# A change to a kernel

A Trainium2 kernel in Tile. Each change is traced through the code before it is run; then its result is given, and at the end why.

## The inputs

From the reference program:

~~~python
D_MODEL = 2048
BATCH = 1
SEQ = 512
DEPTH = 1
CHUNK = 64
Q_BLOCK = 128
D_SSM = D_MODEL // 2
SSD_HEADDIM = 64
SSD_HEADS = D_SSM // SSD_HEADDIM
SSD_GROUPS = 2
SSD_STATE = 128
SSD_CONV = 4
SSD_CONV_DIM = D_SSM + 2 * SSD_GROUPS * SSD_STATE
MLA_V = 128
MLA_HEADS = (D_MODEL - D_SSM) // MLA_V
MLA_NOPE = 128
MLA_ROPE = 64
MLA_Q_RANK = 512
MLA_KV_RANK = 256
ROPE_THETA = 10000.0
D_IN_PROJ = D_SSM + SSD_CONV_DIM + SSD_HEADS + MLA_Q_RANK + MLA_KV_RANK + MLA_ROPE
D_FF = 5632
FFN_CONV = 3
PLE_DIM = 256
NORM_EPS = 1e-6
kernel_name = "hybrid_ssd_mla_convffn_ple_block"
~~~

The reference program's inputs, by name, type and shape:

~~~text
x: float32 [1, 512, 2048]
p: float32 [1, 1, 512, 256]
positions: int32 [1, 512]
mix_norm_w: float32 [1, 2048]
w_in: float32 [1, 2048, 3408]
conv_w: float32 [1, 4, 1536]
conv_b: float32 [1, 1536]
dt_bias: float32 [1, 16]
a_log: float32 [1, 16]
d_skip: float32 [1, 16]
ssd_norm_w: float32 [1, 1024]
q_a_norm_w: float32 [1, 512]
w_q_b: float32 [1, 512, 1536]
kv_a_norm_w: float32 [1, 256]
w_kv_b: float32 [1, 256, 2048]
w_out: float32 [1, 2048, 2048]
ffn_norm_w: float32 [1, 2048]
w_ffn_up: float32 [1, 2048, 11264]
ffn_conv_w: float32 [1, 3, 11264]
ffn_conv_b: float32 [1, 11264]
w_ffn_down: float32 [1, 5632, 2048]
ple_norm_w: float32 [1, 2048]
w_ple_gate: float32 [1, 2048, 2048]
b_ple_gate: float32 [1, 2048]
w_ple_proj: float32 [1, 256, 2048]
ple_post_norm_w: float32 [1, 2048]
final_norm_w: float32 [2048]
~~~

## The kernel

This version passes the check below. Parts that the changes do not touch are left out, as marked.

~~~python
import math
from contextlib import ExitStack
import concourse.bass as bass
import concourse.tile as tile
from concourse import mybir
from concourse._compat import with_exitstack
F32 = mybir.dt.float32
F32R = mybir.dt.float32r
F16 = mybir.dt.float16
BF16 = mybir.dt.bfloat16
F8 = mybir.dt.float8e4
I32 = mybir.dt.int32
AF = mybir.ActivationFunctionType
ALU = mybir.AluOpType
AX = mybir.AxisListType
P = 128
S = 512
NT = S // P
DM = 2048
KT = DM // P
D_SSM = 1024
NH = 16
HD = 64
CH = 64
NST = 128
QR = 512
KVR = 256
MH = 8
NOPE = 128
ROPE = 64
VD = 128
DFF = 5632
PLE = 256
EPS = 1e-6
SCALE = 1.0 / math.sqrt(NOPE + ROPE)
BIG = 3.0e38
EXPO = 0x7F800000
XMAX = 45.26
PI = 3.1415925
RND = 12582912.0
# ... lines 41 to 46 left out
_LAYOUT = [
# ... lines 48 to 53 left out
_OFF = {}
# ... lines 55 to 58 left out
NCONST = _o
NEARLY = 128 + 16 + 4
@with_exitstack
def block_kernel(ctx, tc, ins, out, dbg=None, stop=None):
    nc = tc.nc
    PS = bass.MemoryType.PSUM
# ... lines 65 to 68 left out
    cpool = ctx.enter_context(tc.tile_pool(name="cpool", bufs=1))
    small = ctx.enter_context(tc.tile_pool(name="small", bufs=1))
    wpool = ctx.enter_context(tc.tile_pool(name="wpool", bufs=1))
    spool = ctx.enter_context(tc.tile_pool(name="spool", bufs=57))
    dpool = ctx.enter_context(tc.tile_pool(name="dpool", bufs=1, space=bass.MemoryType.DRAM))
    ph1, php = ctx.enter_context(ExitStack()), ctx.enter_context(ExitStack())
    banks = [php.enter_context(tc.tile_pool(name="psum", bufs=8, space=PS))]
    cnt = [0]
    def nm(s):
        cnt[0] += 1
        return f"{s}_{cnt[0]}"
    def slot(name, dt=F32, shape=(512,)):
        return spool.tile([P, *shape], dt, tag="s", name=nm(name))
    def bank(name):
        return banks[0].tile([P, 512], F32, tag="ps", name=nm(name))
    def tiny(name, w=4, bufs=6):
        return small.tile([P, w], F32, tag=f"t{w}_{bufs}", name=nm(name), bufs=bufs)
    def D(name, ap):
        if dbg is not None:
            dbg(nc, name, ap)
    cst = cpool.tile([P, NCONST], F32, name="cst")
    nc.scalar.dma_start(cst[:, :NEARLY], consts[:, :NEARLY])
    def C(name, a=0, b=None):
        o, w = _OFF[name]
        return cst[:, o + a:o + (w if b is None else b)]
    ident = C("ident")
    onesr = cpool.tile([P, P], F32R, name="onesr")
    nc.vector.memset(onesr.bitcast(F32), 1.0)
    ones = onesr.bitcast(F32)
    def shaped(t, shape):
        if len(shape) == 2:
            return t[:, :shape[0] * shape[1]].rearrange("p (a b) -> p a b", a=shape[0])
        return t[:, :shape[0]]
    def wload(src, shape):
        raw = wpool.tile([P, 1024], F32, tag="raw", name=nm("raw"), bufs=6)
        v = shaped(raw, shape)
        nc.sync.dma_start(v, src)
        return v
    def wparts(shape):
        hi = wpool.tile([P, 1024], F32R, tag="hi", name=nm("whi"), bufs=3)
        lo = wpool.tile([P, 1024], F32R, tag="lo", name=nm("wlo"), bufs=3)
        return shaped(hi, shape), shaped(lo, shape)
    def wsplit(src, shape):
        raw = wload(src, shape)
        hi, lo = wparts(shape)
        nc.scalar.copy(hi, raw)
        nc.vector.tensor_tensor(lo, raw, hi.bitcast(F32), ALU.subtract)
        return hi, lo
    def wunit(w, k0, nk, c0, ncol):
        return wsplit(w[k0 * P:(k0 + nk) * P, c0:c0 + ncol].rearrange("(k p) c -> p k c", p=P),
                      (nk, ncol))
    class Stream:
        def __init__(self, specs):
            self.specs, self.i = specs, 0
            self.nxt = wunit(*specs[0])
        def get(self):
            cur = self.nxt
            self.i += 1
            self.nxt = wunit(*self.specs[self.i]) if self.i < len(self.specs) else None
            return cur
    def acc3(ps, a, b, first, last):
        nc.tensor.matmul(ps, a[0], b[0], start=first, stop=False)
        nc.tensor.matmul(ps, a[0], b[1], start=False, stop=False)
        nc.tensor.matmul(ps, a[1], b[0], start=False, stop=last)
    def cols(w, k, m):
        return w[0][:, k, m * P:(m + 1) * P], w[1][:, k, m * P:(m + 1) * P]
    def split(src, name, new=None):
        hi = (new or slot)(name + "h", F32R)
        lo = (new or slot)(name + "l", F32R)
        nc.scalar.copy(hi, src)
        nc.vector.tensor_tensor(lo, src, hi.bitcast(F32), ALU.subtract)
        return hi, lo
    def split_gain(src, g, name):
        hi = slot(name + "h", F32R)
        lo = slot(name + "l", F32R)
        nc.scalar.activation(hi, src, AF.Copy, scale=g)
        nc.vector.scalar_tensor_tensor(lo, src, g, hi.bitcast(F32), ALU.mult, ALU.subtract)
        return hi, lo
    class SumSq:
        def __init__(self, name):
            self.name, self.n, self.acc, self.last = name, 0, None, None
        def add(self, src, apart=False):
            sq = slot(self.name + "sq")
            nc.scalar.activation(sq, src, AF.Square)
            if self.n == 0:
                self.acc = sq
            elif apart:
                self.last = sq
            else:
                nc.gpsimd.tensor_tensor(self.acc, self.acc, sq, ALU.add)
            self.n += 1
        def tok(self, dim):
            ps = bank(self.name + "ss")
            for t in range(NT):
                vs = [self.acc] if self.last is None else [self.acc, self.last]
                for i, v in enumerate(vs):
                    nc.tensor.matmul(ps[:, t:t + 1], v[:, t * P:(t + 1) * P], ones[:, 0:1],
                                     start=i == 0, stop=i == len(vs) - 1)
            ms = tiny("ms")
            nc.vector.tensor_scalar(ms, ps[:, :NT], 1.0 / dim, EPS, ALU.mult, ALU.add)
            self.rt = tiny("rt")
            nc.gpsimd.tensor_tensor(self.rt, ms, C("mhalf"), ALU.pow)
            return self.rt
        def diag(self):
            hi = small.tile([P, NT], F32R, tag="rth", name=nm("rth"), bufs=2)
            lo = tiny("rtl")
            nc.vector.tensor_copy(hi, self.rt)
            nc.vector.tensor_tensor(lo, self.rt, hi.bitcast(F32), ALU.subtract)
            self.dg = []
            for v in (hi.bitcast(F32), lo):
                d = slot("dg", F32R)
                nc.vector.tensor_tensor(d.rearrange("p (t q) -> p t q", t=NT),
                                        ident.unsqueeze(1).to_broadcast([P, NT, P]),
                                        v.unsqueeze(2).to_broadcast([P, NT, P]), ALU.mult)
                self.dg.append(d)
        def bcast(self):
            pb = bank(self.name + "bc")
            for i in range(2):
                nc.tensor.matmul(pb, onesr, self.dg[i], start=i == 0, stop=i == 1)
            rb = slot(self.name + "rb")
            nc.scalar.copy(rb, pb)
            return rb
    onesb = cpool.tile([P, P], BF16, name="onesb")
    nc.vector.memset(onesb, 1.0)
    junk = cpool.tile([P, 1024], F8, name="junk")
    ncol = [0]
    def scale_sum(st16, *more):
        if len(banks) == 1:
            b, o = bank("tot"), 0
        else:
            b, o = banks[1], ncol[0]
            ncol[0] += 1 + len(more)
        for i, v in enumerate((st16, *more)):
            nc.tensor.matmul(b[:, o + i:o + i + 1], onesb, v, start=True, stop=True)
        return [b[:, o + i:o + i + 1] for i in range(1 + len(more))]
    def scale_of(tot, f):
        t = small.tile([P, 1], F32, tag="sct", name=nm("sct"), bufs=4)
        p = small.tile([P, 1], F32, tag="scp", name=nm("scp"), bufs=12)
        q = small.tile([P, 1], F32, tag="scq", name=nm("scq"), bufs=8)
        nc.vector.tensor_scalar(t, tot, f, 1e-30, ALU.mult, ALU.max)
        nc.vector.tensor_scalar(p.bitcast(I32), t.bitcast(I32), EXPO, None, ALU.bitwise_and)
        nc.vector.tensor_scalar(q.bitcast(I32), t.bitcast(I32), EXPO, EXPO, ALU.bitwise_and, ALU.bitwise_xor)
        return p, q
    def stat16(st):
        s16 = small.tile([P, 1], BF16, tag="st16", name=nm("st16"), bufs=4)
        with nc.allow_low_precision("a bound, used for a power of two"):
            nc.vector.reduce_sum(s16, st, AX.X)
        return s16
    def pair16(src, q, new=None):
        w = src.shape[1]
        t = slot("h16", F16, (2, 512))
        nc.scalar.activation(t[:, 0], src, AF.Copy, scale=q)
        nc.vector.scalar_tensor_tensor(t[:, 1], src, q, t[:, 0], ALU.mult, ALU.subtract)
        return t[:, 0], t[:, 1]
    def drive(main, filler):
        debt = 0.0
        for wait in main:
            debt += wait
            while debt > 0.0 and filler is not None:
                d = next(filler, None)
                if d is None:
                    filler = None
                else:
                    debt -= d
    xd = dpool.tile([KT, P, S], F32, name="xd")
    ext = ph1.enter_context(tc.tile_pool(name="ext1", bufs=1))
    def eslot(name, dt=F32):
        return ext.tile([P, 512], dt, tag="e", name=nm(name), bufs=8)
    xg = []
    n0 = SumSq("n0")
    idle = slot("idle", mybir.dt.bfloat16)
    nc.vector.memset(idle, 0.0)
    nc.scalar.activation(slot("idle")[:, :8], idle[:, :8], AF.Copy, scale=0.0)
    pwarm = bank("warm")
    for _ in range(8):
        nc.tensor.matmul(pwarm, idle[:, :P], idle, start=True, stop=True)
    psA = [bank(f"pa{m}") for m in range(7)]
    wA = []
    xr = [None]
    def prep_x(kt):
        if kt == 0:
            xr[0] = shaped(wpool.tile([P, 1024], F32, tag="raw", name=nm("raw"), bufs=6), (NT, 256))
            for i in range(2):
                nc.sync.dma_start(xr[0][:, :, i * P:(i + 1) * P],
                                  x[:, i * P:(i + 1) * P].rearrange("(t p) f -> p t f", p=P))
        elif kt % 2 == 0:
            xr[0] = wload(x[:, kt * P:(kt + 2) * P].rearrange("(t p) f -> p t f", p=P), (NT, 256))
        pt = bank("xt")
        for t in range(NT):
            nc.tensor.transpose(pt[:, t * P:(t + 1) * P], xr[0][:, t, (kt % 2) * P:(kt % 2 + 1) * P], ident)
        xg.append(split_gain(pt, C("mixg", kt, kt + 1), "xg"))
        xt = slot("xt")
        nc.vector.tensor_copy(xt, pt)
        nc.gpsimd.dma_start(xd[kt], xt)
        n0.add(xt)
    def prep_w(kt):
        raw = wload(w_in[kt * P:(kt + 1) * P, 2560:3408], (848,))
        hi, lo = wparts((848,))
        for a, b, o in (((0, 256, 16), (256, 832, 16)) if kt == 0 else ((0, 832, 16),)) + ((832, 848, -832),):
            nc.scalar.copy(hi[:, a:b], raw[:, a + o:b + o])
            nc.vector.tensor_tensor(lo[:, a:b], raw[:, a + o:b + o], hi[:, a:b].bitcast(F32), ALU.subtract)
        wA.append((hi, lo))
    lead = 3
    nx = nw = 0
    for kt in range(KT):
        while nx < min(KT, kt + 1 + min(lead, kt + 1)):
            prep_x(nx)
            nx += 1
        while nw < min(KT, kt + 2):
            prep_w(nw)
            nw += 1
        if kt == 3:
            nc.sync.dma_start(cst[:, NEARLY:], consts[:, NEARLY:])
        if kt == KT - 1:
            n0.tok(DM)
            n0.diag()
        hi, lo = wA[kt]
        for m in range(7):
            if kt == KT - 1 and m == 5:
                rb0 = n0.bcast()
            c0, c1 = m * P, min(848, (m + 1) * P)
            acc3(psA[m][:c1 - c0], (hi[:, c0:c1], lo[:, c0:c1]), xg[kt], kt == 0, kt == KT - 1)
# ... lines 291 to 294 left out
    for m in range(6):
        t = slot("qa")
        nc.vector.tensor_tensor(t, psA[m], rb0, ALU.mult)
        (qa if m < 4 else kva).append(t)
        (nq if m < 4 else nk).add(t)
    kd = slot("kd")
# ... lines 301 to 331 left out
    xs = ext.tile([P, 8, S], F32, tag="big", name="xs", bufs=1)
# ... lines 333 to 399 left out
    def rotate(dst, src, rows, co, si):
        tmp = slot("rt")
        for b0 in range(0, rows, 64):
            nc.vector.tensor_tensor(tmp[b0:b0 + 32], src[b0 + 32:b0 + 64], si[b0 + 32:b0 + 64], ALU.mult)
            nc.vector.tensor_tensor(tmp[b0 + 32:b0 + 64], src[b0:b0 + 32], si[b0:b0 + 32], ALU.mult)
        nc.vector.tensor_tensor(dst[:rows], src[:rows], co[:rows], ALU.mult)
        nc.vector.tensor_tensor(dst[:rows], dst[:rows], tmp[:rows], ALU.add)
    A = {}
# ... lines 408 to 430 left out
    def mla_split():
        A["kg"] = [split_gain(kva[j], C("kvag", j, j + 1), "kg") for j in range(2)]
        yield 0.0
        A["qg"] = [split_gain(qa[j], C("qag", j, j + 1), "qg") for j in range(4)]
        yield 3.0
# ... lines 436 to 441 left out
    dtt = small.tile([P, 4, 64], F32, name="dtt")
    cda = small.tile([P, 8, 16], F32, name="cda")
    dtt = small.tile([P, NT, 64], F32, name="dtt")
    cda = small.tile([P, NT, 16], F32, name="cda")
    adh = small.tile([P, NT, 16], F32R, name="adh")
    adl = small.tile([P, NT, 16], F32, name="adl")
    strictr = cpool.tile([P, P], F32R, name="strictr")
# ... lines 449 to 462 left out
    def h3(t, h=8):
        return t.rearrange("p (h d) -> p h d", h=h)
    def ssd_group(g):
        G = {}
# ... lines 467 to 469 left out
        def seg_a(q):
# ... lines 471 to 476 left out
            for hh in range(2):
                for i, part in enumerate((adh.bitcast(F32), adl)):
# ... lines 479 to 481 left out
                    eng.tensor_tensor(h3(t, 4), part[:, q, h0:h0 + 4].unsqueeze(2).to_broadcast([P, 4, P]),
                                      C("tri").unsqueeze(1).to_broadcast([P, 4, P]), ALU.mult)
                    v["rh"].append(t)
            px = bank("px")
            for j in range(4):
# ... lines 487 to 492 left out
            bt = v["bt"] = small.tile([P, P], F32, tag="bt", name=nm("bt"), bufs=2)
            nc.scalar.copy(bt, pb[:, :P])
            cbm = v["cbm"] = small.tile([P, P], F32, tag="cbm", name=nm("cbm"), bufs=2)
            nc.vector.tensor_tensor(cbm, pb[:, P:2 * P], C("tri"), ALU.mult)
        def seg_b(q):
# ... lines 498 to 501 left out
            for hh in range(2):
# ... lines 503 to 511 left out
                nc.vector.tensor_tensor(h3(el, 4), h3(el, 4), v["cbm"].unsqueeze(1).to_broadcast([P, 4, P]),
                                        ALU.mult)
                v["el"].append(el)
            if q > 0:
                pe = bank("pe")
# ... lines 517 to 603 left out
    def mla_weights(hp):
        wq = []
        for u in range(2):
# ... lines 607 to 609 left out
            for a, b, w, o in ((0, 256, 128, 0), (256, 384, 64, 128)):
                for k in range(2):
# ... lines 612 to 615 left out
                    nc.vector.tensor_tensor(lv, rv, hv.bitcast(F32), ALU.subtract)
            wq.append((hi, lo))
        return wq
    def mla_pair(hp):
        qn, kn, kf, qf, qst = [], [], [], [], []
        wkv = wunit(w_kv_b, 0, 2, hp * 512, 512)
        for m in range(2):
# ... lines 623 to 626 left out
            nc.vector.tensor_tensor(t, ps, rk, ALU.mult)
            kf.append(t)
            kn.append(split(t, "kn"))
        wq = mla_weights(hp)
        for m in range(3):
# ... lines 632 to 637 left out
            else:
                rotate(t, ps, 128, cosq, sinq)
            qf.append(t)
            if m < 2:
                qn.append(split(t, "qn"))
                continue
            for i in range(2):
# ... lines 645 to 647 left out
                nc.vector.tensor_tensor(st_[o], t[r], st_[r].bitcast(F32), ALU.subtract)
                qst.append(st_)
        wv = [t.rearrange("p k (h c) -> p k h c", h=2)[:, :, :, P:] for t in wkv]
        vh, vl = eslot("vh", F32R), eslot("vl", F32R)
# ... lines 652 to 654 left out
        for t in range(NT):
# ... lines 656 to 660 left out
            if t < 3:
# ... lines 662 to 664 left out
                nc.vector.scalar_tensor_tensor(lo, ps, rkt, hi.bitcast(F32), ALU.mult, ALU.subtract)
                vp.append((hi, lo))
            else:
                nc.scalar.activation(vf[:, :256], ps, AF.Copy, scale=rkt)
                vp.append(vf[:, :256])
        if hp == 0:
            D("qn", qf[0])
# ... lines 672 to 702 left out
        def transposes(i):
            for kb in range(NT):
# ... lines 705 to 713 left out
                else:
                    pf = small.tile([P, P], F32, tag="pf", name=nm("pf"), bufs=2)
                    nc.scalar.copy(pf, pt[:, cs])
                    pt_parts[i, kb] = pf
        def values(i):
# ... lines 719 to 729 left out
            if j == 0:
                ym[0] = ext.tile([P, 8, S], F32R, tag="big", name="ymh", bufs=1)
# ... lines 732 to 764 left out
    def w_out_specs(half):
        return [(w_out, half * 8 + u * 4, 4, cu * 256, 256) for cu in range(8) for u in range(2)]
    pnd = dpool.tile([NT, 4, P, 512], F32, name="pnd")
    prs = small.tile([P, NT], F32, name="prs")
    class Proj:
        def __init__(self):
            praw = wload(p.rearrange("(t p) f -> p t f", p=P), (NT, 256))
            self.pp = []
            for k in range(2):
                pt = bank("ppt")
                for t in range(NT):
                    nc.tensor.transpose(pt[:, t * P:(t + 1) * P], praw[:, t, k * P:(k + 1) * P], ident)
                self.pp.append(split(pt, "pT"))
            self.raw, self.w = [], []
        def load(self, nb):
            self.raw.append(wload(w_proj[:, nb * 512:(nb + 1) * 512].rearrange("(k p) c -> p k c", p=P), (2, 512)))
        def split(self, nb):
            hi, lo = wparts((2, 512))
            nc.scalar.copy(hi, self.raw[nb])
            nc.vector.tensor_tensor(lo, self.raw[nb], hi.bitcast(F32), ALU.subtract)
            self.w.append((hi, lo))
        def mm(self, nb, *ts):
            w = self.w[nb]
            for t in ts:
                a = slice(t * P, (t + 1) * P)
                ps = bank("pp")
                for k in range(2):
                    acc3(ps, (self.pp[k][0][:, a], self.pp[k][1][:, a]), (w[0][:, k], w[1][:, k]),
                         k == 0, k == 1)
                pr = slot("prj")
                nc.scalar.copy(pr, ps)
                nc.gpsimd.dma_start(pnd[t, nb], pr)
    pss = small.tile([P, NT, 4], F32, name="pss")
    pload = {}
    def proj_load(t, nb, new):
        pload[t, nb] = new("prj")
        nc.sync.dma_start(pload[t, nb], pnd[t, nb])
    def proj_square(t, nb):
        nc.scalar.activation(junk[:, :512], pload[t, nb], AF.Square, accum_out=pss[:, t, nb:nb + 1], saturate=False)
    def proj_norm():
        ms = tiny("ms")
        nc.vector.reduce_sum(ms, pss, AX.X)
        nc.vector.tensor_scalar(ms, ms, 1.0 / DM, EPS, ALU.mult, ALU.add)
        nc.gpsimd.tensor_tensor(prs, ms, C("mhalf"), ALU.pow)
    def chain(*gens):
        for g in gens:
            yield from g
    def mla():
        for hp in range(4):
            yield from mla_pair(hp)
# ... lines 815 to 820 left out
    next(gn)
    fill = w_out_gen(0, Stream(w_out_specs(0)), lambda j: None)
    drive(main, fill)
    for _ in fill:
# ... lines 825 to 827 left out
    def gain_hi(j):
        xg[j] = slot("xgh", F32R), slot("xgl", F32R)
        nc.scalar.activation(xg[j][0], xT[j], AF.Copy, scale=C("pleg", j, j + 1))
        n2.add(xT[j])
    def gain_lo(j):
        nc.vector.scalar_tensor_tensor(xg[j][1], xT[j], C("pleg", j, j + 1), xg[j][0].bitcast(F32),
                                       ALU.mult, ALU.subtract)
    NCK = DFF // 512
    class Scaled:
        def __init__(self, specs):
            self.specs, self.loaded, self.seen, self.summed, self.parted, self.done = specs, 0, 0, 0, 0, 0
            self.raw, self.sum, self.parts, self.p, self.q = {}, {}, {}, {}, {}
            self.st, self.st16, self.st16old, self.tot = {}, {}, {}, {}
            self.size = {}
            for sp in specs:
                self.size[sp[5]] = self.size.get(sp[5], 0) + 1
        def load(self, upto):
            while self.loaded < min(upto, len(self.specs)):
                i = self.loaded
                w, k0, nk, c0, ncol, g, blocks = self.specs[i]
                if i and i % 7 == 0:
                    r = ext2.tile([P, 1024], F32, tag="raw", name=nm("raw"), bufs=1)
                else:
                    r = wpool.tile([P, 1024], F32, tag="raw", name=nm("raw"), bufs=6)
                self.raw[i] = r
                nc.sync.dma_start(shaped(r, (nk, ncol)),
                                  w[k0 * P:(k0 + nk) * P, c0:c0 + ncol].rearrange("(k p) c -> p k c", p=P))
                self.loaded += 1
        def look(self, upto):
            while self.seen < min(upto, self.loaded):
                i = self.seen
                g = self.specs[i][5]
                if g not in self.st:
                    self.st[g] = [small.tile([P, 4], F32, tag="wst", name=nm("wst"), bufs=4), 0]
                st = self.st[g]
                nc.scalar.activation(junk, self.raw[i], AF.Abs, accum_out=st[0][:, st[1]:st[1] + 1],
                                     saturate=False)
                st[1] += 1
                self.seen += 1
        def stat(self):
            for g in [g for g, st in self.st.items() if st[1] == self.size[g]]:
                st, n = self.st.pop(g)
                self.st16[g] = stat16(st[:, :n])
        def early(self):
            self.st16old.update(self.st16)
            self.st16 = {}
        def total(self):
            if self.st16old:
                self.tot.update(zip(self.st16old, scale_sum(*self.st16old.values())))
                self.st16old = {}
        def scale(self):
            for g in list(self.tot):
                self.p[g], self.q[g] = scale_of(self.tot.pop(g), 2.0 ** -13)
        def sums(self, upto):
            while self.summed < min(upto, self.loaded):
                i = self.summed
                if self.specs[i][6]:
                    r = self.raw[i].rearrange("p (a b c) -> p a b c", a=2, b=4)
                    t = self.sum[i] = ext2.tile([P, 4, 2, P], F32, tag="sum", name=nm("sum"), bufs=3)
                    e = nc.gpsimd.tensor_tensor
                    e(t[:, 0], r[:, :, 0], r[:, :, 2], ALU.add)
                    e(t[:, 1], t[:, 0], r[:, :, 1], ALU.subtract)
                    e(t[:, 2], r[:, :, 1], r[:, :, 0], ALU.subtract)
                    e(t[:, 3], r[:, :, 3], t[:, 1], ALU.subtract)
                self.summed += 1
        def two(self, src, q, tag):
            n = 1
            for d in src.shape[1:]:
                n *= d
            t = wpool.tile([P, 2, n], F16, tag=tag, name=nm("w16"), bufs=3)
            v = [t[:, i] if len(src.shape) == 2 else t[:, i].rearrange("p (a b) -> p a b", a=src.shape[1])
                 for i in range(2)]
            nc.scalar.activation(v[0], src, AF.Copy, scale=q)
            nc.vector.scalar_tensor_tensor(v[1], src, q, v[0], ALU.mult, ALU.subtract)
            return t
        def split(self, upto):
            while self.parted < min(upto, len(self.specs)) and self.specs[self.parted][5] in self.q:
                i = self.parted
                r, q = self.raw.pop(i), self.q[self.specs[i][5]]
                if self.specs[i][6]:
                    a = self.two(r.rearrange("p (a b) -> p a b", a=2)[:, :, P:], q, "hi")
                    b = self.two(self.sum.pop(i).rearrange("p s a b -> p (s a b)"), q, "lo")
                    self.parts[i] = (a.rearrange("p s (a b c) -> p s a b c", a=2, b=3),
                                     b.rearrange("p s (i a c) -> p s a i c", i=4, a=2))
                else:
                    self.parts[i] = self.two(r, q, "hi")
                self.parted += 1
        def step(self):
            i = self.done
            self.early()
            self.stat()
            for f in first.pop(i, []):
                f()
            self.split(i + 3)
            self.load(i + 10)
            if i:
                self.look(i + 9)
            self.sums(i + 5)
            for f in agenda.pop(i, []):
                f()
            self.done += 1
            return self.parts.pop(i), self.specs[i][5]
        def mid(self):
            self.total()
            self.scale()
    first, agenda = {}, {}
    def plan(d, k, f):
        d.setdefault(fw.done + k - 1, []).append(f)
    PLAIN = 4
    def up_specs(c, gi):
        h, part = gi // 2, gi % 2
        return [(w_up, u * 4, 4, part * DFF + c * 512 + h * 256, 256, ("u", c, gi), c > 0 or gi >= PLAIN)
                for u in range(4)]
    def down_specs(c, cu):
        return [(w_down, c * 4, 4, cu * 256, 256, ("d", c, cu // 2), False)]
    work = []
    for c in range(NCK):
        for gi in range(4):
            work.append(("u", c, gi))
            d = (c - 2, 3) if gi == 0 else (c - 1, gi - 1)
            if d[0] >= 0:
                work.append(("d", *d))
    work += [("d", NCK - 2, 3)] + [("d", NCK - 1, i) for i in range(4)]
    fspecs = []
    for kind, c, i in work:
        if kind == "u":
            fspecs += up_specs(c, i)
        else:
            fspecs += down_specs(c, 2 * i) + down_specs(c, 2 * i + 1)
    fw = Scaled(fspecs)
    gst = tiny("gst", 1, 1)
    nc.vector.tensor_reduce(gst, C("ffng"), AX.X, ALU.max, apply_absolute_value=True)
    gp, gq = scale_of(scale_sum(stat16(gst))[0], 4 * XMAX * 2.0 ** -13)
    gs = small.tile([P, KT], F32, name="gs")
    nc.vector.tensor_scalar(gs, C("ffng"), gq, None, ALU.mult)
    cup = small.tile([P, 1], F32, name="cup")
    nc.vector.tensor_scalar(cup, gp, 0.25, None, ALU.mult)
    proj = None
    n = 0
    for _ in w_out_gen(1, Stream(w_out_specs(1)), lambda j: n1.add(xT[j], j == KT - 1)):
        n += 1
        if n == 2:
            proj = Proj()
        elif n == 6:
            fw.load(3)
        elif n in (8, 9, 10):
            fw.look(n - 7)
        elif n == 11:
            proj.load(0)
            proj.split(0)
        elif n == 13:
            fw.load(4)
            fw.look(4)
            fw.stat()
        elif n == 15:
            fw.st16old, fw.st16 = fw.st16, {}
            fw.mid()
            proj.load(1)
    D("x1", xT[5])
    xz, x0, x1, x3, x2 = {}, {}, {}, {}, {}
    lo_, hi_ = slice(0, 256), slice(256, 512)
    def two_parts(t, a, src, b):
        nc.scalar.copy(t[:, 0, a], src[:, b])
        nc.vector.tensor_tensor(t[:, 1, a], src[:, b], t[:, 0, a], ALU.subtract)
    def prep_norm(j):
        xz[j] = slot("z")
        nc.vector.scalar_tensor_tensor(xz[j], xT[j], gs[:, j:j + 1], rb1, ALU.mult, ALU.mult)
    def prep_a(j):
        if j + 2 < KT:
            prep_norm(j + 2)
        t = (x0, x1)[j % 2][j // 2] = slot("x16", F16, (2, 512))
        two_parts(t, slice(0, 512), xz[j], slice(0, 512))
    def prep_sums(kp):
        z0, z1 = xz[2 * kp], xz[2 * kp + 1]
        e = nc.gpsimd.tensor_tensor
        e(z0[:, lo_], z0[:, hi_], z0[:, lo_], ALU.subtract)
        e(z0[:, hi_], z1[:, hi_], z0[:, hi_], ALU.subtract)
        e(z1[:, hi_], z1[:, hi_], z0[:, lo_], ALU.subtract)
        e(z1[:, lo_], z1[:, hi_], z1[:, lo_], ALU.subtract)
    def prep_b(kp):
        x3[kp] = slot("x16", F16, (2, 512))
        two_parts(x3[kp], slice(0, 512), xz.pop(2 * kp), slice(0, 512))
        if kp % 2 == 0:
            x2[kp] = slot("x16", F16, (2, 512))
        two_parts(x2[kp // 2 * 2], (lo_, hi_)[kp % 2], xz[2 * kp + 1], hi_)
    def prep_c(kp):
        two_parts(x0[kp], hi_, xz.pop(2 * kp + 1), lo_)
    def blocks(kp):
        def v(t, c):
            return t[:, 0, c], t[:, 1, c]
        return (v(x0[kp], lo_), v(x1[kp], lo_), v(x1[kp], hi_), v(x3[kp], lo_),
                v(x2[kp // 2 * 2], (lo_, hi_)[kp % 2]), v(x3[kp], hi_), v(x0[kp], hi_))
    feed = ctx.enter_context(ExitStack())
    feed.enter_context(tc.manual_schedule())
    ph1.close()
    ph2 = ctx.enter_context(ExitStack())
    ext2 = ph2.enter_context(tc.tile_pool(name="ext2", bufs=1))
    proj.load(2)
    proj.mm(0, 0, 1)
    proj.split(1)
    proj.load(3)
    n1.tok(DM)
    n1.diag()
    proj.mm(0, 2, 3)
    proj.split(2)
    rb1 = n1.bcast()
    fw.load(5)
    prep_norm(0)
    prep_norm(1)
    for t in range(NT):
        prep_a(t)
        proj.mm(1, t)
    proj.split(3)
    fw.load(6)
    for t in range(NT):
        prep_a(4 + t)
        proj.mm(2, t)
    fw.split(1)
    fw.load(8)
    for t in range(NT):
        proj.mm(3, t)
    php.close()
    banks[0] = ctx.enter_context(tc.tile_pool(name="psum2", bufs=7, space=PS))
    psumt = ctx.enter_context(tc.tile_pool(name="psumt", bufs=1, space=PS))
    banks.append(psumt.tile([P, 512], F32, name="tots"))
    def fslot(name, dt=F32):
        return ext2.tile([P, 512], dt, tag="f", name=nm(name), bufs=3)
    def blocks_mm(q, parts, u):
        a, b = parts
        for p in range(2):
            b11, b21, b22, t1, t2, t3, t4 = blocks(u * 2 + p)
            a11, a22, a12 = [(a[:, 0, p, i], a[:, 1, p, i]) for i in range(3)]
            B = [(b[:, 0, p, i], b[:, 1, p, i]) for i in range(4)]
            for bank_, half, wt, xx in (
                    (0, 0, a12, b21), (0, 1, B[1], t2), (1, 0, a11, b11), (1, 1, a22, t4),
                    (2, 0, B[0], t1), (2, 1, B[3], b22), (3, 0, B[2], t3)):
                ps = q[bank_][:, half * 256:half * 256 + 256]
                st0, sp0 = u == 0 and p == 0, u == 3 and p == 1
                for i, (wi, xi) in enumerate(((0, 0), (0, 1), (1, 0))):
                    nc.tensor.matmul(ps, wt[wi], xx[xi], start=st0 and i == 0 and half == 0,
                                     stop=sp0 and i == 2, skip_group_check=True)
            if p == 0:
                fw.mid()
    def plain_mm(q, parts, u):
        w = parts.rearrange("p s (k c) -> p s k c", c=256)
        for k in range(4):
            x = (x0, x1)[k % 2][u * 2 + k // 2]
            for m in range(2):
                acc3(q[m], cols((w[:, 0], w[:, 1]), k, m), (x[:, 0], x[:, 1]), u + k == 0, u + k == 6)
            if k == 1:
                fw.mid()
    def blocks_out(q, e):
        p1, u2 = e[:, 0], e[:, 4]
        tt = nc.vector.tensor_tensor
        def halves(t):
            return t.rearrange("p (a b) -> p a b", a=2)
        tt(e[:, 2::2], halves(q[0]), p1.unsqueeze(1).to_broadcast([P, 2, 256]), ALU.add)
        tt(e[:, 3], q[2][:, :256], u2, ALU.add)
        tt(e[:, 1], q[3][:, :256], u2, ALU.add)
        tt(e[:, 0], e[:, 1], q[1][:, 256:], ALU.subtract)
        tt(e[:, 1:4:2], halves(q[2]), e[:, 1:4:2], ALU.add)
    squares = [(t, nb) for t in range(NT) for nb in range(4)]
    class Up:
        def __init__(self, c):
            self.c, self.gv, self.gate, self.parts = c, [None] * 4, [None] * 2, []
            self.st = small.tile([P, 4], F32, tag="gst", name=nm("gst"), bufs=2)
        def group(self, gi):
            h, part = gi // 2, gi % 2
            plain = self.c == 0 and gi < PLAIN
            q = [bank("pu") for _ in range(2 if plain else 4)]
            for u in range(4):
                n = gi * 4 + u
                if self.c == 0:
                    if n == 2:
                        for kp in (7, 0, 1, 2, 3, 4, 5, 6):
                            plan(agenda, 1, lambda kp=kp: prep_sums(kp))
                    if n == 0:
                        for j in range(8, 12):
                            plan(agenda, 1, lambda j=j: (prep_a(j), fw.look(j - 3)))
                    if n == 1:
                        plan(first, 1, fw.early)
                        for j in range(12, 16):
                            plan(agenda, 1, lambda j=j: prep_a(j))
                    if 8 <= n < 12:
                        plan(agenda, 1, lambda kp=n * 2 - 16: (prep_b(kp), prep_b(kp + 1)))
                if 15 <= self.c * 16 + n < 19:
                    plan(agenda, 1, lambda kp=(self.c * 16 + n - 15) * 2: (prep_c(kp), prep_c(kp + 1)))
                parts, g = fw.step()
                (plain_mm if plain else blocks_mm)(q, parts, u)
            t = part * 44 + self.c * 4 + h * 2
            taps, o = [], []
            e = None if plain else ext2.tile([P, 5, 256], F32, tag="e", name=nm("e"), bufs=2)
            us = q if plain else [e.rearrange("p a b -> p (a b)")[:, m * 512:m * 512 + 512] for m in range(2)]
            final = self.c == NCK - 1 and gi == 3
            def out():
                taps.append(small.tile([P, 6], F32, tag="taps", name=nm("taps"), bufs=3))
                nc.vector.tensor_scalar(taps[0], C("fcw", t * 3, t * 3 + 6), fw.p[g], cup, ALU.mult, ALU.mult)
                if not plain:
                    blocks_out(q, e)
            def tap(d, m):
                nc.vector.scalar_tensor_tensor(o[m][:, d:], us[m][:, :S - d], taps[0][:, m * 3 + 2 - d:m * 3 + 3 - d],
                                               o[m][:, d:], ALU.mult, ALU.add)
            def conv0():
                for m in range(2):
                    o.append((fslot if part else slot)("o"))
                    nc.scalar.activation(o[m], us[m], AF.Identity, scale=taps[0][:, m * 3 + 2:m * 3 + 3],
                                         bias=C("fcb", t + m, t + m + 1))
            def conv1():
                for m in range(2):
                    tap(1, m)
                    if plain or final:
                        tap(2, m)
            def conv2():
                for m in range(2):
                    if not plain and not final:
                        nc.scalar.activation(us[m], us[m], AF.Copy, scale=taps[0][:, m * 3:m * 3 + 1])
            def conv3():
                for m in range(2):
                    if not plain and not final:
                        nc.gpsimd.tensor_tensor(o[m][:, 2:], o[m][:, 2:], us[m][:, :S - 2], ALU.add)
                    if part:
                        (nc.vector if final else nc.gpsimd).tensor_tensor(self.gate[m], self.gate[m], o[m], ALU.mult)
            def done():
                for m in range(2):
                    if part == 0:
                        nc.scalar.activation(o[m], o[m], AF.Silu)
                    else:
                        i = h * 2 + m
                        self.gv[i] = self.gate[m]
                        nc.scalar.activation(junk[:, :512], self.gv[i], AF.Abs, accum_out=self.st[:, i:i + 1],
                                             saturate=False)
                if part == 0:
                    self.gate = o
            if not plain:
                plan(first, 1, lambda: nc.scalar.copy(e[:, 0], q[1][:, :256]))
            w = ((1, 1, 2, 2, 2, 2) if final else (1, 1, 2, 3, 3, 4) if plain else
                 (1, 2, 3, 4, 5, 6) if self.c == 0 else (1, 2, 3, 4, 5, 6))
            for k, f in zip(w, (out, conv0, conv1, conv2, conv3, done)):
                plan(first if f is out and (self.c, gi) == (1, 0) else agenda, k, f)
            if squares and self.c > 1:
                t_nb = squares.pop(0)
                plan(agenda, 2, lambda: proj_load(*t_nb, fslot))
                plan(agenda, 4, lambda: proj_square(*t_nb))
                if not squares:
                    plan(agenda, 4, proj_norm)
            if gi == 3:
                a, b, c = (3, 4, 4) if final else (7, 8, 8) if self.c == 0 else (7, 9, 10)
                plan(first, a, self.stat)
                plan(agenda, b, lambda: self.pair(0))
                plan(agenda, c, lambda: self.pair(2))
        def stat(self):
            fw.st16old[self] = stat16(self.st)
        def pair(self, a):
            self.parts += [pair16(v, fw.q[self]) for v in self.gv[a:a + 2]]
    n2 = SumSq("n2")
    def ffn_down(up, cu, inv):
        w, g = fw.step()
        w = w.rearrange("p s (k c) -> p s k c", c=256)
        if cu % 2 == 0:
            inv = small.tile([P, 1], F32, tag="inv", name=nm("inv"), bufs=3)
            nc.vector.tensor_scalar(inv, fw.p[g], fw.p[up], 0.25, ALU.mult, ALU.mult)
        pss = [bank("pn"), bank("pn")]
        for m in range(2):
            for k in range(4):
                acc3(pss[m], cols((w[:, 0], w[:, 1]), k, m), up.parts[k], k == 0, k == 3)
            if m == 0:
                fw.mid()
        for m in range(2):
            j = cu * 2 + m
            nc.vector.scalar_tensor_tensor(xT[j], pss[m], inv, xT[j], ALU.mult, ALU.add)
            if up.c == NCK - 1:
                plan(agenda, 1, lambda j=j: gain_hi(j))
                plan(agenda, 2, lambda j=j: gain_lo(j))
        return inv
    ups = {}
    for kind, c, i in work:
        if kind == "u":
            if i == 0:
                ups[c] = Up(c)
            ups[c].group(i)
        else:
            if c == NCK - 1 and i == 3:
                st = Stream([(w_gate, u * 2, 2, nb * 512, 512) for nb in range(4) for u in range(8)])
            inv = ffn_down(ups[c], 2 * i, None)
            ffn_down(ups[c], 2 * i + 1, inv)
    for k in sorted(agenda):
        for f in agenda.pop(k):
            f()
    D("x2", xT[5])
    feed.close()
    ph2.close()
    ext3 = ctx.enter_context(tc.tile_pool(name="ext3", bufs=1))
    bcs = []
    for name in ("ple_post_norm_w", "b_ple_gate", "final_norm_w"):
        b = ext3.tile([P, DM], F32, name=name)
        nc.sync.dma_start(b, ins[name][0:1, :].to_broadcast([P, DM]))
        bcs.append(b)
    pwb, bgb, fwb = bcs
    fss = small.tile([P, NT, 4], F32, name="fss")
    fms = small.tile([P, NT], F32, name="fms")
    xk, pn = {}, {}
    def x_back(nb, t):
        px = bank("pxt")
        for j in range(4):
            nc.tensor.transpose(px[:, j * P:(j + 1) * P], xT[nb * 4 + j][:, t * P:(t + 1) * P], ident)
        xk[t, nb] = slot("xk")
        nc.scalar.copy(xk[t, nb], px)
    def embed(nb, t):
        cs = slice(nb * 512, (nb + 1) * 512)
        pn[t, nb] = slot("pn")
        nc.sync.dma_start(pn[t, nb], pnd[t, nb])
        nc.vector.scalar_tensor_tensor(pn[t, nb], pn[t, nb], prs[:, t:t + 1], pwb[:, cs], ALU.mult, ALU.mult)
    rt2 = [None]
    gts = {}
    def gate_a(t, nb, ps):
        gt = gts[t, nb] = ext3.tile([P, 512], F32, tag="gt", name=nm("gt"), bufs=4)
        nc.vector.scalar_tensor_tensor(gt, ps, rt2[0][:, t:t + 1], bgb[:, nb * 512:(nb + 1) * 512],
                                       ALU.mult, ALU.add)
        nc.scalar.activation(gt, gt, AF.Sigmoid)
    def gate_b(t, nb):
        cs = slice(nb * 512, (nb + 1) * 512)
        gt, o = gts[t, nb], pn[t, nb]
        nc.vector.tensor_tensor(o, gt, o, ALU.mult)
        nc.vector.tensor_tensor(o, xk[t, nb], o, ALU.add)
        nc.scalar.activation(gt, o, AF.Square, accum_out=fss[:, t, nb:nb + 1])
        if nb < 3:
            nc.gpsimd.tensor_tensor(o, o, fwb[:, cs], ALU.mult)
        if nb == 2:
            nc.vector.reduce_sum(fms[:, t:t + 1], fss[:, t, :3], AX.X)
            nc.vector.tensor_scalar(fms[:, t:t + 1], fms[:, t:t + 1], 1.0 / DM, EPS, ALU.mult, ALU.add)
    frs = {}
    def final_a(t):
        ms = tiny("fm", 1, 4)
        nc.vector.tensor_scalar(ms, fss[:, t, 3:4], 1.0 / DM, fms[:, t:t + 1], ALU.mult, ALU.add)
        frs[t] = tiny("fr", 1, 4)
        nc.gpsimd.tensor_tensor(frs[t], ms, C("mhalf", 0, 1), ALU.pow)
    def final_b(t, nb):
        cs = slice(nb * 512, (nb + 1) * 512)
        o, fr = pn[t, nb], frs[t]
        if nb == 3:
            nc.vector.scalar_tensor_tensor(o, o, fr, fwb[:, cs], ALU.mult, ALU.mult)
        elif nb == 2 and t == NT - 1:
            nc.vector.tensor_scalar(o, o, fr, None, ALU.mult)
        else:
            nc.scalar.activation(o, o, AF.Copy, scale=fr)
        (nc.scalar if nb == 1 and t == NT - 1 else nc.sync).dma_start(out[t * P:(t + 1) * P, cs], o)
    def gate_mm(ps, t, w, kt):
        ts = slice(t * P, (t + 1) * P)
        acc3(ps, (xg[kt][0][:, ts], xg[kt][1][:, ts]), (w[0][:, kt % 2], w[1][:, kt % 2]),
             kt == 0, kt == KT - 1)
    for nb in range(4):
        ps = [bank("pg") for _ in range(NT)]
        late = 3 if nb == 3 else 0
        for u in range(8 - late):
            w = st.get()
            for k in range(2):
                for t in range(NT):
                    gate_mm(ps[t], t, w, u * 2 + k)
            if nb == 0 and u >= 1 and u <= 4:
                for t in range(NT):
                    x_back(u - 1, t)
            if nb == 0 and u == 5:
                rt2[0] = n2.tok(DM)
            if u == 4:
                for t in range(NT):
                    embed(nb, t)
        if late:
            ws = [st.get() for _ in range(late)]
            with tc.manual_schedule():
                for t in range(NT):
                    for i, w in enumerate(ws):
# ... lines 1299 to 1315 left out
_INV_FREQ = [
# ... lines 1317 to 1325 left out
_W = ["w_in", "w_q_b", "w_kv_b", "w_out", "w_ffn_up", "w_ffn_down", "w_ple_gate", "w_ple_proj"]
def _arrays(inputs):
# ... lines 1328 to 1330 left out
    def cols(v):
        return v.reshape(-1, P).T
    def pad(v):
        o = np.zeros((P, v.shape[1]), f)
        o[:v.shape[0]] = v
        return o
    i, j = np.arange(P)[:, None], np.arange(P)[None, :]
    fr = np.array(_INV_FREQ, f)
    parts = {
# ... lines 1340 to 1345 left out
        "freq": np.tile(fr, 4)[:, None],
# ... lines 1347 to 1366 left out
def kernel(**inputs):
# ... lines 1368 to 1374 left out
    for name, a in _arrays(inputs).items():
        arrays[f"in_{name}_dram"] = a
        aps[name] = nc.dram_tensor(f"in_{name}_dram", a.shape, _mybir.dt.from_np(a.dtype),
                                   kind="ExternalInput").ap()
    out = nc.dram_tensor("out_0_dram", (S, DM), F32, kind="ExternalOutput").ap()
# ... lines 1380 to 1384 left out
~~~

## The check

Each version is built for the chip and then run in the instruction-level simulator with its race detector on. The run must end, and the outputs must be finite and agree with the reference within bounds. A version can fail by a data race, a semaphore race, a deadlock, NaN or inf, wrong values, a read of memory that it has not written, or a refusal by the build. The simulator fills memory that was never written with NaN and refuses most reads of bytes that still belong to an earlier tile. Tile gives a tile its slot at its first write; tiles of one tag take their slots in the order in which the code first writes them, while other ready work may be reordered; a deadlock over slots is found when the kernel is built.

## Change 1, to the kernel above

~~~diff
--- before.py
+++ after.py
@@ -196,8 +196,8 @@
         if len(banks) == 1:
             b, o = bank("tot"), 0
         else:
-            b, o = banks[1], ncol[0]
-            ncol[0] += 1 + len(more)
+            b, o = banks[1][ncol[0] % 8], 0
+            ncol[0] += 1
         for i, v in enumerate((st16, *more)):
             nc.tensor.matmul(b[:, o + i:o + i + 1], onesb, v, start=True, stop=True)
         return [b[:, o + i:o + i + 1] for i in range(1 + len(more))]
@@ -952,6 +952,10 @@
     for kind, c, i in work:
         if kind == "u":
             fspecs += up_specs(c, i)
+            if (c, i) == (NCK - 1, 3):
+                fspecs += down_specs(NCK - 2, 3)
+        elif (c, i) == (NCK - 2, 1):
+            fspecs += down_specs(c, 2)
         else:
             fspecs += down_specs(c, 2 * i) + down_specs(c, 2 * i + 1)
     fw = Scaled(fspecs)
@@ -1049,7 +1053,7 @@
     php.close()
     banks[0] = ctx.enter_context(tc.tile_pool(name="psum2", bufs=7, space=PS))
     psumt = ctx.enter_context(tc.tile_pool(name="psumt", bufs=1, space=PS))
-    banks.append(psumt.tile([P, 512], F32, name="tots"))
+    banks.append([psumt.tile([P, 64], F32, name=f"tots{i}") for i in range(8)])
     def fslot(name, dt=F32):
         return ext2.tile([P, 512], dt, tag="f", name=nm(name), bufs=3)
     def blocks_mm(q, parts, u):
@@ -1110,8 +1114,8 @@
                             plan(agenda, 1, lambda j=j: prep_a(j))
                     if 8 <= n < 12:
                         plan(agenda, 1, lambda kp=n * 2 - 16: (prep_b(kp), prep_b(kp + 1)))
-                if 15 <= self.c * 16 + n < 19:
-                    plan(agenda, 1, lambda kp=(self.c * 16 + n - 15) * 2: (prep_c(kp), prep_c(kp + 1)))
+                if 13 <= self.c * 16 + n < 17:
+                    plan(agenda, 1, lambda kp=(self.c * 16 + n - 13) * 2: (prep_c(kp), prep_c(kp + 1)))
                 parts, g = fw.step()
                 (plain_mm if plain else blocks_mm)(q, parts, u)
             t = part * 44 + self.c * 4 + h * 2
@@ -1171,7 +1175,7 @@
                 if not squares:
                     plan(agenda, 4, proj_norm)
             if gi == 3:
-                a, b, c = (3, 4, 4) if final else (7, 8, 8) if self.c == 0 else (7, 9, 10)
+                a, b, c = (4, 5, 5) if final else (7, 8, 8) if self.c == 0 else (8, 10, 11)
                 plan(first, a, self.stat)
                 plan(agenda, b, lambda: self.pair(0))
                 plan(agenda, c, lambda: self.pair(2))
@@ -1205,6 +1209,10 @@
             if i == 0:
                 ups[c] = Up(c)
             ups[c].group(i)
+            if (c, i) == (NCK - 1, 3):
+                ffn_down(ups[NCK - 2], 3, inv1)
+        elif (c, i) == (NCK - 2, 1):
+            inv1 = ffn_down(ups[c], 2, None)
         else:
             if c == NCK - 1 and i == 3:
                 st = Stream([(w_gate, u * 2, 2, nb * 512, 512) for nb in range(4) for u in range(8)])
~~~

### Trace

1. The hunks, in order.
- `scale_sum`: once `banks` has two entries, `b` becomes tile `ncol[0] % 8` of a list. Columns start at 0, and `ncol` rises by 1 per call. This touches PSUM.
- `fspecs`: chunk 9's down block cu=3 moves from right after cu=2 to right after the four specs of u(10,3). This touches the `raw` slots and the group `("d", 9, 1)`.
- `banks.append`: one [128,512] tile `tots` becomes eight [128,64] tiles `tots0..7` in pool `psumt`, bufs=1.
- `prep_c` is planned for n=13..16 in place of 15..18. This touches `x0` and `xz`.
- `pair`/`stat` plans go from 3,4,4 to 4,5,5 and from 7,9,10 to 8,10,11.
- The work loop calls `ffn_down(.., 2, ..)` at d(9,1) and `ffn_down(.., 3, inv1)` after u(10,3).

2. `scale_sum` writes `b[:, o + i:o + i + 1]` with `onesb`, a BF16 matmul into F32 PSUM. A call with k operands writes columns 0..k-1, and 64 columns are enough. `start=True, stop=True` makes each write stand alone, so a cleared written-bit loses no partial sum. Does a returned view outlive its tile's reuse? `mid` runs `total` and then `scale` at once, so the DVE read is traced before the next call, and a tile returns eight calls later. The order of that reuse is tracked because the name is the same tile. No stale value comes from the index.

3. Where do the eight tiles live? `banks[0]` is opened with `bufs=7`, and its tag `ps` holds [128,512] F32 = 2048 B. That is one bank each, so seven banks. Pool `psumt` has `bufs=1`. The passing code gives it one tile of 2048 B, and 7 + 1 = 8 banks, the whole PSUM (the Trainium skill's page PSUM — Partial Sum Buffer: 8 banks of 2 KiB per partition).

4. Do the eight new tiles share one slot? They carry no `tag`, only `name=f"tots{i}"`. The passing code settles how a tagless tile is keyed. In `bcs`, three tiles are made by `b = ext3.tile([P, DM], F32, name=name)` in one bufs=1 pool, under one variable `b`. All three are used together afterwards as `pwb`, `bgb`, `fwb`. They therefore hold separate slots, keyed by name. `tots0..tots7` are likewise eight tags with one slot each.

5. Do eight slots of 64*4 = 256 B pack into one bank? As bytes, 8*256 = 2048 would fit exactly. Tile pads each PSUM slot to a bank, however, and two live PSUM tiles never share one. So `psumt` asks for eight banks, and with `psum2` that makes 15 against 8. `php.close()` returns only the former pool's eight banks, and both new pools stay open on `ctx` to the end. The demand does not fit on any schedule.

6. Next, the spec order. Let a be the index of down (9,2). Then a+1..a+4 are u(10,3) and a+5 is down (9,3). `size[("d",9,1)]` is 2, so `stat` acts only once both are seen. `look(i + 9)` covers indices up to i+8, so a+5 is seen at step a-3. `stat` picks it up at step a-2, `early` moves it at a-1, and `mid` of a-1 makes `q`. The first `split` able to take a is in step a.

7. Is that in time for the slots? The rhythm is `split(i + 3)` then `load(i + 10)`: at step i index i+2 is split and index i+9 is loaded, over 6+1 `raw` slots. An up group b..b+3 in the passing code is seen at b-5, gets `stat` at b-4 and `mid` at b-3, and is split at b-2, exactly when needed. Here, at step a-2, the split of a is refused and `load` reaches a+7. Tiles a..a+6 hold all seven slots, so the DMA of a+7 must wait for the split of a.

8. Does anything before that split need a+7? Step a-1 runs `look(a + 8)`, a ScalarE `AF.Abs` read of `raw[a+7]`. The split of a begins with `nc.scalar.activation(v[0], src, AF.Copy, scale=q)`, written in step a. The region is under `tc.manual_schedule()`, and the Trainium skill's PSUM page states that ScalarE's queue is strict FIFO. The look waits for the DMA, the DMA for the slot, and the slot for a later ScalarE instruction: a cycle. Index a+7 does exist, since the down blocks of d(9,2), d(9,3) and d(10,*) follow a+5 and run to a+17. This is a second fault, a slot deadlock.

9. `prep_c` at n=13..16: `prep_c(kp)` overwrites the `hi_` half of `x0[kp]`, which plain groups read whole as `x = (x0, x1)[k % 2][...]`. At n=13 the agenda runs inside `fw.step()`, before that step's `plain_mm`, and writes `x0[0]`, `x0[1]`. Group gi=3 at n=13 has u=1 and reads `x0[2]`, `x0[3]`. At n=14 it writes 2 and 3 while u=2 reads 4 and 5; at n=15 it writes 4 and 5 while u=3 reads 6 and 7; n=16 writes 6 and 7 after those reads. u=0 read 0 and 1 at n=12. The writes always trail the last plain read. `prep_b` at n=8..11 has already written `x3`, `x2` and left `xz[2*kp+1]`. This closes.

10. Pair timing: from the end of u(c,3), the steps to d(c,0) are 2+4+2+4 = 12, and pairs come at 10 and 11. For the final chunk the steps are now 1+2+2 = 5, and both pairs fall in step 5, whose plan key is `fw.done + 4`. d(10,0) starts on the sixth step, after them. The order of `ffn_down` calls matches the spec order, and `inv1` (tag `inv`, bufs=3) has no later `inv` allocated before its use. These close.

11. Weighing: two faults are independent of timing. The PSUM demand of 15 banks is a matter of pool size, which must be settled before slots can be handed out in scheduling. The `raw` cycle appears only when slots are assigned. The forecast is that the build refuses the kernel for PSUM space, with the slot deadlock next behind it.

Verdict before the run: the build refuses it (chance of passing: 3 in 100).

### Result

The version was refused by the build.

~~~text
ValueError: Not enough space for pool "psumt" with 16 kb per partition, max_allocated=0 in MemoryType.PSUM. There was 1 banks left
  Pool allocated at kernel.py:1055
  line 1389, in kernel: block_kernel(tc, aps, out)
~~~

## Trying a fix

Steps 3 to 5 name the fault of the message: "psumt" asks for 16 kb, its eight `tots` slots padded to 2 KiB banks, where the seven of "psum2" leave 1. Steps 6 to 8 name the `raw` cycle behind it, removed here by giving down block cu=3 of chunk 9 its own scale.

~~~diff
--- before.py
+++ after.py
@@ -940,5 +940,6 @@
                 for u in range(4)]
     def down_specs(c, cu):
-        return [(w_down, c * 4, 4, cu * 256, 256, ("d", c, cu // 2), False)]
+        gd = 4 if (c, cu) == (NCK - 2, 3) else cu // 2
+        return [(w_down, c * 4, 4, cu * 256, 256, ("d", c, gd), False)]
     work = []
     for c in range(NCK):
@@ -1054,5 +1055,6 @@
     banks[0] = ctx.enter_context(tc.tile_pool(name="psum2", bufs=7, space=PS))
     psumt = ctx.enter_context(tc.tile_pool(name="psumt", bufs=1, space=PS))
-    banks.append([psumt.tile([P, 64], F32, name=f"tots{i}") for i in range(8)])
+    tots = psumt.tile([P, 512], F32, name="tots")
+    banks.append([tots[:, i * 64:(i + 1) * 64] for i in range(8)])
     def fslot(name, dt=F32):
         return ext2.tile([P, 512], dt, tag="f", name=nm(name), bufs=3)
@@ -1188,5 +1190,5 @@
         w, g = fw.step()
         w = w.rearrange("p s (k c) -> p s k c", c=256)
-        if cu % 2 == 0:
+        if inv is None:
             inv = small.tile([P, 1], F32, tag="inv", name=nm("inv"), bufs=3)
             nc.vector.tensor_scalar(inv, fw.p[g], fw.p[up], 0.25, ALU.mult, ALU.mult)
@@ -1211,7 +1213,7 @@
             ups[c].group(i)
             if (c, i) == (NCK - 1, 3):
-                ffn_down(ups[NCK - 2], 3, inv1)
+                ffn_down(ups[NCK - 2], 3, None)
         elif (c, i) == (NCK - 2, 1):
-            inv1 = ffn_down(ups[c], 2, None)
+            ffn_down(ups[c], 2, None)
         else:
             if c == NCK - 1 and i == 3:
~~~

One 2 KiB tile fits the remaining bank, and its eight 64-column views keep the rotation. With group sizes of 1, block a gets `q` at step a-6 and is split at a-2, before `load` takes a+7; a+5 gets `q` at a-1 and is split at a+3. The extra group adds one `scp` and one `scq`; about 8 `scp` tiles follow Up(9)'s before its last use, under 12. The remaining risk is an unseen slot conflict from the moved order. Chance of passing: 85 in 100.

The patched version passed the check.

The run confirms that the one-bank tile with eight views builds, and that the whole change then passes; the patched version was not run on a chip. The patch cures the shortage and keeps the rotation and the moved down block, giving up only the eight separate tiles and the scale that cu=2 and cu=3 of chunk 9 shared. No run showed the `raw` cycle, so the need for the separate scale rests on the recount.

## Why change 1 failed

The deciding rule is that each PSUM slot is padded to a whole bank, whatever the bytes in use. It is Tile's allocation rule; the size of the PSUM is the Trainium skill's PSUM page's. Before the change, the single tile `tots` took one slot, and the columns counted by `ncol` divided it without any further slot.

The rule behind the second fault, which no run showed, is that a tile's slot must be freed by work that does not itself wait on the tile that needs the slot. Before the change, both down blocks of a scale group were adjacent in `fspecs`, so `q` was ready before `split` reached the first.

On a chip. The build refuses this version, so no program exists and nothing reaches a chip.

The trace in hindsight. Steps 3 to 5 decided it and hold: seven banks for `psum2`, one slot per name and padding to a bank. The 16 kb of the message, eight slots of 2 KiB, settles both separate slots and padding.

Steps 6 to 8 named a second fault, and recounting gives the same indices. That cycle was not run, because the build stopped earlier. The patched version leaves the two blocks apart in `fspecs` and gives each its own scale, so the split of a no longer waits for a+5 to be seen. It keeps `prep_c` at 13 and the later pair times, as steps 9 and 10 allowed.

To carry over. When a change cuts one PSUM tile into several small ones with no shared tag and different names, count a whole bank for each slot, that is for each name times its `bufs`, and add the banks of every pool still open, whatever the bytes in use.
